# A change to a kernel

A Trainium2 kernel in Tile. Each change is traced through the code before it is run; then its result is given, and at the end why.

## The inputs

From the reference program:

~~~python
D_MODEL = 2048
BATCH = 1
SEQ = 256
DEPTH = 1
HEAD_DIM = 128
NORM_EPS = 1e-6
SB_HEADS = 8
SB_WIDTH = SB_HEADS * HEAD_DIM
SB_BLOCK = 128
CONV_WIDTH = 1024
CONV_KERNEL = 31
SGU_WIDTH = 1024
SGU_GROUPS = 8
SGU_CHUNK = 128
DIL_PATTERNS = ((128, 1), (512, 4), (2048, 16))
DIL_NGROUPS = 3
DIL_SLOTS = 8
DIL_WIDTH = DIL_SLOTS * HEAD_DIM
DIL_BLOCK = 128
N_BRANCH = 4
BRANCH_WIDTH = 1024
IN_SIZES = (SB_WIDTH, SB_WIDTH, SB_WIDTH, SB_WIDTH,
            CONV_WIDTH, CONV_WIDTH, CONV_WIDTH,
            SGU_WIDTH, SGU_WIDTH, SGU_WIDTH,
            DIL_NGROUPS * DIL_WIDTH, DIL_NGROUPS * DIL_WIDTH,
            DIL_WIDTH, DIL_WIDTH)
IN_WIDTH = 18432
kernel_name = "hybrid_sb_conv_sgu_dilated_block"
_first_inputs = setup_inputs
_narrow_inputs = setup_inputs
~~~

The reference program's inputs, by name, type and shape:

~~~text
x: float32 [1, 256, 2048]
norm_g: float32 [1, 2048]
w_in: float32 [1, 2048, 18432]
conv_w: float32 [1, 31, 1024]
conv_b: float32 [1, 1024]
conv_ln_g: float32 [1, 1024]
conv_ln_b: float32 [1, 1024]
sgu_ln_g: float32 [1, 1024]
sgu_ln_b: float32 [1, 1024]
sgu_w: float32 [1, 8, 128, 128]
sgu_b: float32 [1, 8, 128]
w_branch: float32 [1, 4, 1024, 2048]
w_gate: float32 [1, 2048, 8192]
b_gate: float32 [1, 8192]
w_out: float32 [1, 2048, 2048]
final_g: float32 [2048]
~~~

## The kernel

This version passes the check below.

~~~python
from contextlib import ExitStack
import numpy as np
import concourse.bass as bass
import concourse.tile as tile
from concourse import mybir
from concourse._compat import with_exitstack
F32 = mybir.dt.float32
F32R = mybir.dt.float32r
AF = mybir.ActivationFunctionType
ALU = mybir.AluOpType
AX = mybir.AxisListType
P = 128
S = 256
D = 2048
KD = D // P
BW = 1024
KB = BW // P
NH = 8
TAPS = 31
EPS = 1e-6
SCALE = 128 ** -0.5
NEG = -1.0e30
LOAD_AHEAD = 5
ADD_AHEAD = 4
SPLIT_AHEAD = 2
OFF = dict(a_q=0, a_k=1024, a_v=2048, a_g=3072, b_a=4096, b_b=5120, b_g=6144,
           c_u=7168, c_v=8192, c_g=9216, d_q=10240, d_k=13312, d_v=16384, d_g=17408)
BRANCH = dict(a=0, b=1, c=2, d=3)
def weight_plan():
    plan = []
    for n in ("b_a", "b_b", "b_g", "a_q", "a_k", "a_g", "c_u", "c_g", "d_g", "d_q", "d_k"):
        plan += [("in", OFF[n] // P + i) for i in range(24 if n in ("d_q", "d_k") else 8)]
    for n in ("d_v", "a_v", "c_v"):
        plan += [("inN", OFF[n] // 512 + c, q) for c in range(2) for q in range(4)]
    plan += [("gateN", g, q) for g in range(16) for q in range(4)]
    plan += [("brN", b, c, q) for b in range(4) for c in range(4) for q in range(2)]
    plan += [("out", c, q) for c in range(4) for q in range(4)]
    return plan
C_ID, C_ONE, C_SEL, C_NEGM, C_TRI = 0, 128, 256, 272, 656
C_K = 272
C_N = 784
V_NG, V_CW, V_CB, V_LG, V_LB = 0, 16, 264, 272, 280
V_N = 288
@with_exitstack
def hybrid_block(ctx: ExitStack, tc, w, x, xT, vec, bg, bgb, cst, dmask, sgu_wT, sgu_lg, sgu_lb, sgu_b, final_g, out):
    nc = tc.nc
    V, A, T = nc.vector, nc.scalar, nc.tensor
    cp = ctx.enter_context(tc.tile_pool(name="cst", bufs=1))
    big = ctx.enter_context(tc.tile_pool(name="big", bufs=1))
    s_p = ctx.enter_context(tc.tile_pool(name="s", bufs=4))
    ph_p = ctx.enter_context(tc.tile_pool(name="ph", bufs=2))
    v_p = ctx.enter_context(tc.tile_pool(name="v", bufs=1))
    st_p = ctx.enter_context(tc.tile_pool(name="st", bufs=6))
    hi_p = ctx.enter_context(tc.tile_pool(name="hi", bufs=3))
    lo_p = ctx.enter_context(tc.tile_pool(name="lo", bufs=3))
    ev_p = ctx.enter_context(tc.tile_pool(name="ev", bufs=2))
    qk_p = ctx.enter_context(tc.tile_pool(name="qk", bufs=4))
    so_p = ctx.enter_context(tc.tile_pool(name="so", bufs=5))
    sm2_p = ctx.enter_context(tc.tile_pool(name="ml", bufs=2))
    sm_p = ctx.enter_context(tc.tile_pool(name="sm", bufs=2))
    dr_p = ctx.enter_context(tc.tile_pool(name="dr", bufs=1, space=bass.MemoryType.DRAM))
    ps_x = ctx.enter_context(tc.tile_pool(name="psx", bufs=2, space=bass.MemoryType.PSUM))
    ps_n = ctx.enter_context(tc.tile_pool(name="psn", bufs=2, space=bass.MemoryType.PSUM))
    ps_t = ctx.enter_context(tc.tile_pool(name="pst", bufs=2, space=bass.MemoryType.PSUM))
    ps_s = ctx.enter_context(tc.tile_pool(name="pss", bufs=2, space=bass.MemoryType.PSUM))
    ctx.enter_context(tc.manual_schedule(engines={mybir.EngineType.PE, mybir.EngineType.Activation, mybir.EngineType.DVE, mybir.EngineType.SP}))
    index = {e: n for n, e in enumerate(weight_plan())}
    used = set()
    def split(hi, lo, src):
        A.activation(hi, src, AF.Copy)
        V.tensor_sub(lo, src, hi.bitcast(F32))
    def new_hi():
        return hi_p.tile([P, 2048], F32R, tag="hi", name="hi")
    def new_lo():
        return lo_p.tile([P, 2048], F32R, tag="lo", name="lo")
    def load(expect):
        used.add(expect)
        st = st_p.tile([P, 2048], F32, tag="st", name="st")
        nc.sync.dma_start(st[:], w[index[expect]])
        return st
    class Job:
        def __init__(self, src, mm, plus=None, post=None, keep=None, split=None, prev=None, size=1.0):
            self.src, self.mm, self.plus, self.post, self.keep, self.split = src, mm, plus, post, keep, split
            self.prev, self.size, self.cut = prev, size, False
        def do_load(self):
            src = self.src
            self.st = None if src is None else src() if callable(src) else load(src)
            self.other = load(self.plus) if self.plus is not None else None
            if self.keep is not None:
                self.keep(self.st)
        def do_add(self):
            if self.other is not None:
                if self.prev is not None and not self.prev.cut:
                    self.prev.do_lo()
                V.tensor_add(self.st[:], self.st[:], self.other[:])
        def do_hi(self):
            if self.split is None:
                self.hl = new_hi()[:], new_lo()[:]
                A.activation(self.hl[0], self.st[:], AF.Copy)
        def do_lo(self):
            if self.split is not None:
                if not self.cut:
                    self.hl = self.split(self.st)
            elif not self.cut:
                V.tensor_sub(self.hl[1], self.st[:], self.hl[0].bitcast(F32))
            self.cut = True
    prog, queue, calls = [], [], {}
    now, mains = [0], [0]
    def later(n, fn):
        t, left = now[0], n
        while left > 0 and t + 1 < len(prog):
            t += 1
            left -= prog[t].size
        calls.setdefault(max(t, now[0] + 1), []).append(fn)
    def when(ready, fn):
        if ready():
            fn()
        else:
            later(0.5, lambda: when(ready, fn))
    def step(n=1):
        for _ in range(min(n, len(queue))):
            prog.append(queue.pop(0))
    def put(job):
        prog.append(job)
        mains[0] += 1
        if mains[0] % 2 == 0:
            step()
    def run():
        n = len(prog)
        stages = ((LOAD_AHEAD, "do_load"), (SPLIT_AHEAD, "do_hi"), (ADD_AHEAD, "do_add"), (SPLIT_AHEAD, "do_lo"))
        begun = [0] * len(stages)
        while now[0] < n:
            t = now[0]
            for k, (ahead, name) in enumerate(stages):
                while begun[k] < min(n, t + ahead + 1):
                    getattr(prog[begun[k]], name)()
                    begun[k] += 1
            job = prog[t]
            job.mm(*job.hl)
            if job.post is not None:
                job.post()
            for fn in calls.pop(t, ()):
                fn()
            now[0] += 1
        while calls:
            for fn in calls.pop(now[0], ()):
                fn()
            now[0] += 1
    vec_sb = cp.tile([P, V_N], F32, name="vec_sb")
    nc.scalar.dma_start(vec_sb[:, 0:V_CW], vec[:, 0:V_CW])
    cst_sb = cp.tile([P, C_K], F32, name="cst_sb")
    warm = sm_p.tile([P, 2], F32, tag="rc", bufs=1, name="warm")
    nc.gpsimd.memset(warm[:], 1.0)
    A.activation(warm[:], warm[:], AF.Copy)
    ident = cst_sb[:, C_ID:C_ID + P]
    ones = cst_sb[:, C_ONE:C_ONE + P]
    def phase(name, dtype=F32):
        return ph_p.tile([P, 2048], dtype, tag="ph", name=name)
    def rsqrt(dst, src, n, shape):
        w = shape[1]
        sc = (so_p.tile([P, 2, w], F32, tag="so", name="rs") if w == S else
              ev_p.tile([P, 2, w], F32, tag=f"rs{w}", bufs=1, name="rs"))
        vp, sq = sc[:, 0, :], sc[:, 1, :]
        V.tensor_scalar(vp, src, 1.0 / n, EPS, op0=ALU.mult, op1=ALU.add)
        A.activation(sq, vp, AF.Sqrt)
        V.reciprocal(dst, sq)
        if shape[1] == 1:
            V.scalar_tensor_tensor(sq, dst, vp, dst, op0=ALU.mult, op1=ALU.mult)
        else:
            V.tensor_mul(sq, dst, dst)
            V.tensor_mul(sq, sq, vp)
        V.tensor_scalar(sq, sq, -0.5, 1.5, op0=ALU.mult, op1=ALU.add)
        V.tensor_mul(dst, dst, sq)
    xt = [phase(f"xt{i}")[:].rearrange("p (k t) -> p k t", k=KB) for i in range(2)]
    xuh = [s_p.tile([P, KB, S], F32R, tag="s", name=f"xuh{i}") for i in range(2)]
    xul = [s_p.tile([P, KB, S], F32R, tag="s", name=f"xul{i}") for i in range(2)]
    xhl = big.tile([P, KD, 2 * S], F32R, tag="xhl", name="xhl")
    rstd = sm_p.tile([P, S], F32, tag="mean", bufs=1, name="rstd")
    rstd_n = cp.tile([P, 2], F32, name="rstd_n")
    def load_x(k, n):
        nc.sync.dma_start(xt[k // 8][:, k % 8:k % 8 + n, :], xT[:, k:k + n, :])
    def norm_g(k):
        return vec_sb[:, V_NG + k:V_NG + k + 1]
    def split_x(k):
        h, l = xuh[k // 8][:, k % 8, :], xul[k // 8][:, k % 8, :]
        A.activation(h, xt[k // 8][:, k % 8, :], AF.Copy, scale=norm_g(k))
        V.scalar_tensor_tensor(l, xt[k // 8][:, k % 8, :], norm_g(k), h.bitcast(F32), op0=ALU.mult, op1=ALU.subtract)
    def h_squares():
        box["red"], rd2 = (so_p.tile([P, 2, S], F32, tag="so", name=n) for n in ("red", "rd2"))
        red = box["red"]
        for q in range(4):
            part = st_p.tile([P, 4, S], F32, tag="st", name="xsq")[:]
            A.activation(part, xt[q // 2][:, 4 * (q % 2):4 * (q % 2) + 4, :], AF.Square)
            V.tensor_reduce((red if q < 2 else rd2)[:, q % 2, :], part.rearrange("p k t -> p t k"),
                            axis=AX.X, op=ALU.add)
        V.tensor_add(red[:], red[:], rd2[:])
    def h_rms():
        red = box["red"]
        pst = ps_s.tile([P, 512], F32, tag="s", name="pst")
        T.matmul(pst[:, :S], ones, red[:, 0, :], start=True, stop=False)
        T.matmul(pst[:, :S], ones, red[:, 1, :], start=False, stop=True)
        rsqrt(rstd[:], pst[:, :S], float(D), [P, S])
    def h_split(q):
        for k in range(4 * q, 4 * q + 4):
            xk = xt[k // 8][:, k % 8, :]
            V.scalar_tensor_tensor(xk, xk, norm_g(k), rstd[:], op0=ALU.mult, op1=ALU.mult)
        ks = slice(4 * q, 4 * q + 4)
        split(xhl[:, ks, 0:S], xhl[:, ks, S:2 * S], xt[q // 2][:, 4 * (q % 2):4 * (q % 2) + 4, :])
    def h_rstd():
        psn = ps_s.tile([P, 512], F32, tag="s", name="psn")
        for b in range(2):
            T.matmul(psn[:, b:b + 1], rstd[0:1, b * P:(b + 1) * P], ones[0:1, 0:1], start=True, stop=True)
        V.tensor_copy(rstd_n[:], psn[:, 0:2])
    box = {}
    def mm_t(ps, weights, rhs):
        hi, lo = weights
        for k in range(KD):
            o = k * P
            def full(start, stop):
                T.matmul(ps[:], hi[:, o:o + P], rhs[:, k, :], start=start, stop=stop)
            def half():
                T.matmul(ps[:, 0:S], lo[:, o:o + P], rhs[:, k, 0:S], start=False, stop=False)
            if k < KD - 1:
                full(k == 0, False)
                half()
            else:
                half()
                full(False, True)
    def ft(name, i):
        return ("in", OFF[name] // P + i)
    def proj_t(e0, e1, hook, funcs=(None, None)):
        box = {}
        def mm(j):
            def fn(hi, lo):
                if j == 0:
                    box["dst"] = qk_p.tile([P, 2, S], F32, tag="qk", name="dst")
                box["ps"] = ps_t.tile([P, 512], F32, tag="t", name="ps")
                mm_t(box["ps"], (hi, lo), xhl)
            return fn
        def post(j):
            def fn():
                dst, ps = box["dst"], box["ps"]
                bt = ev_p.tile([P, S], F32, tag="bt", name="bt")
                A.activation(bt[:], ps[:, S:2 * S], AF.Copy)
                V.tensor_add(dst[:, j, :], ps[:, 0:S], bt[:])
                if funcs[j] is not None:
                    later(1, lambda: A.activation(dst[:, j, :], dst[:, j, :], funcs[j]))
                if j:
                    hook(dst)
            return fn
        for j, e in enumerate((e0, e1)):
            put(Job(e, mm(j), post=post(j)))
    def mm_n(ps, weights, k0, lh, first, last, tbs=(0, 1)):
        hi, lo = weights
        for kk in range(4):
            o = kk * 512
            for tb in tbs:
                st = first and kk == 0
                sp = last and kk == 3
                T.matmul(ps[tb][:], lh(k0 + kk, 0, tb), hi[:, o:o + 512], start=st, stop=False)
                T.matmul(ps[tb][:], lh(k0 + kk, 0, tb), lo[:, o:o + 512], start=False, stop=False)
                T.matmul(ps[tb][:], lh(k0 + kk, 1, tb), hi[:, o:o + 512], start=False, stop=sp)
    def n_banks(i, name):
        pool, tag = ((ps_n, "n"), (ps_t, "t"))[i % 2]
        return [pool.tile([P, 512], F32, tag=tag, name=name) for _ in range(2)]
    def x_lh(k, part, tb):
        return xhl[:, k, part * S + tb * P:part * S + (tb + 1) * P]
    def xu_lh(k, part, tb):
        return (xul if part else xuh)[k // 8][:, k % 8, tb * P:(tb + 1) * P]
    def first_job(q, expect, mm):
        def src():
            used.add(expect)
            st = st_p.tile([P, 2048], F32, tag="st", name="st")
            pieces = (4, 2, 1, 1)[q]
            n = 2048 // pieces
            for c in range(pieces):
                nc.sync.dma_start(st[:, c * n:(c + 1) * n], w[index[expect]][:, c * n:(c + 1) * n])
                if q == 0 and c < 2:
                    load_x(2 * c, 2)
                if q == 1:
                    load_x(4 + 4 * c, 4)
                if q == 2:
                    load_x(12, 4)
            return st
        def cut(st):
            n = 512 if q == 0 else 1024
            hi, lo = new_hi()[:], new_lo()[:]
            for o in range(0, 2048, n):
                for k in range(n // 512):
                    split_x(4 * q + o // 512 + k)
                split(hi[:, o:o + n], lo[:, o:o + n], st[:, o:o + n])
            return hi, lo
        return Job(src, mm, split=cut)
    sx = {}
    def make_sx():
        def pair(name):
            t = st_p.tile([P, 2, KB, P], F32, tag="st", name=name)
            return t[:, 0], t[:, 1]
        def quarter(q, k0, t0):
            V.tensor_add(q, xhl[:, k0:k0 + KB, t0:t0 + P].bitcast(F32), xhl[:, k0:k0 + KB, S + t0:S + t0 + P].bitcast(F32))
        def put(name, src):
            t = s_p.tile([P, 2, KB, P], F32R, tag="s", name=name)
            split(t[:, 0], t[:, 1], src)
            sx[name] = t
        def s1():
            a21, a22 = box["a21"], box["s1"] = pair("a2")
            quarter(a21, 0, P)
            quarter(a22, KB, P)
            V.tensor_sub(a22, a21, a22)
            put("s1", a22)
        def s2():
            a11, _ = box["a11"], box["a12"] = pair("a1")
            quarter(a11, 0, 0)
            V.tensor_sub(box["s1"], box["s1"], a11)
            put("s2", box["s1"])
        def s3():
            V.tensor_sub(box["a11"], box["a11"], box["a21"])
            put("s3", box["a11"])
        def n4():
            quarter(box["a12"], KB, 0)
            V.tensor_add(box["a12"], box["a12"], box["s1"])
            put("n4", box["a12"])
        for i, fn in enumerate((s1, s2, s3, n4)):
            later(i + 1, fn)
    def x_part(name):
        if name in ("a11", "a12", "a22"):
            k0, t0 = (0 if name == "a11" else KB), (P if name == "a22" else 0)
            return lambda k, part: xhl[:, k0 + k, part * S + t0:part * S + t0 + P]
        return lambda k, part: sx[name][:, part, k, :]
    def group(expect, sink, bias=None):
        box, ts, bs = {}, {}, {}
        def tile_of(c, h, j):
            return expect(c, 2 * h + j)
        def keep(name):
            t = box[name[1]] = so_p.tile([P, 512], F32, tag="so", name=name[1])
            A.activation(t[:], box[name[0]][:], AF.Copy)
        def done(tb, c, op, a, b, t):
            if op is not None:
                op(box[t][:], box[a][:], box[b][:])
            sink(tb, c, box[t], op is not None)
        def half(acc, name, j, src, plus=None, first=False, post=None, keep=None, prev=None):
            def mm(hi, lo):
                lh = x_part(name)
                if first and j == 0:
                    pool, tag = (ps_x, "x") if acc == "X" else (ps_n, "n")
                    ps = box[acc] = pool.tile([P, 512], F32, tag=tag, name=acc)
                    if bias is not None and acc != "Y":
                        r = bias + (8 if acc == "Z" else 0)
                        T.matmul(ps[:], sel[:, r:r + 1].to_broadcast([P, P]), bgr[:], start=True, stop=False)
                ps = box[acc]
                fresh = first and j == 0 and (bias is None or acc == "Y")
                for kk in range(4):
                    k, o = 4 * j + kk, kk * 512
                    for i, (part, w_) in enumerate(((0, hi), (0, lo), (1, hi))):
                        T.matmul(ps[:], lh(k, part), w_[:, o:o + 512], start=fresh and kk == i == 0,
                                 stop=j == 1 and kk == 3 and i == 2, skip_group_check=not first)
            return Job(src, mm, plus=plus, post=post if j else None, keep=keep, prev=prev, size=0.5)
        def held(j):
            return lambda: ts[j]
        V_ = V
        p1 = [half("X", "a11", j, tile_of(0, 0, j), first=True, keep=lambda st, j=j: ts.__setitem__(j, st),
                   post=lambda: keep(("X", "p1"))) for j in range(2)]
        p2 = [half("Y", "a12", j, tile_of(0, 1, j), first=True,
                   post=lambda: done(0, 0, V_.tensor_add, "Y", "p1", "p1")) for j in range(2)]
        p5 = [half("Z", "s1", j, held(j), plus=tile_of(1, 0, j), first=True, prev=p1[j],
                   post=lambda: keep(("Z", "p5"))) for j in range(2)]
        p6 = [half("X", "s2", j, held(j), plus=tile_of(1, 1, j), prev=p5[j],
                   post=lambda: keep(("X", "u2"))) for j in range(2)]
        p3 = [half("Z", "n4", j, tile_of(1, 1, j),
                   post=lambda: done(0, 1, V_.tensor_sub, "Z", "u2", "u2")) for j in range(2)]
        p7 = [half("X", "s3", j, tile_of(1, 0, j), plus=tile_of(1, 1, j),
                   post=lambda: done(1, 1, V_.tensor_sub, "p5", "X", "p5")) for j in range(2)]
        p4 = [half("X", "a22", j, held(j), plus=tile_of(0, 1, j), prev=p6[j],
                   post=lambda: done(1, 0, None, "X", "X", "X")) for j in range(2)]
        return p1 + p2 + p5 + p6 + p3 + p7 + p4
    g_dr = dr_p.tile([4, 2, P, D], F32, name="g_dr")
    y_dr = {b: dr_p.tile([P, KB, S], F32, name=f"y_dr_{b}") for b in BRANCH}
    m_dr = dr_p.tile([2, P, D], F32, name="m_dr")
    bgr = cp.tile([P, 512], F32R, name="bgr")
    sel = cp.tile([P, 16], F32R, name="sel")
    def gate_bias_load():
        b0, b1 = box["b0"], box["b1"] = [so_p.tile([P, 512], F32, tag="so", name=f"b{i}") for i in range(2)]
        nc.gpsimd.dma_start(b0[:], bg[0])
        nc.gpsimd.dma_start(b1[:], bg[1])
    def gate_bias():
        b0, b1 = box["b0"], box["b1"]
        V.tensor_add(b0[:], b0[:], b1[:])
        A.activation(sel[:], cst_sb[:, C_SEL:C_SEL + 16], AF.Copy)
        A.activation(bgr[:], b0[:], AF.Copy)
        V.tensor_sub(bgr[32:64, :], b0[32:64, :], bgr[32:64, :].bitcast(F32))
    def gate_group(b, cc):
        bi = BRANCH[b]
        def sink(tb, c, t, in_sbuf):
            def fn():
                g = t if in_sbuf else so_p.tile([P, 512], F32, tag="so", name="g")
                A.activation(g[:], t[:], AF.Sigmoid)
                o = (2 * cc + c) * 512
                nc.scalar.dma_start(g_dr[bi, tb, :, o:o + 512], g[:])
                stored.add((b, 2 * cc + c, tb))
            later(1, fn)
        return group(lambda c, q: ("gateN", bi * 4 + 2 * cc + c, q), sink, bias=bi * 2 + cc)
    def gate_plain(b, c):
        bi, acc = BRANCH[b], {}
        def fetch():
            acc["b"] = sm2_p.tile([P, 512], F32, tag="ml", name="bgb")
            o = c * 512
            nc.gpsimd.dma_start(acc["b"][:], bgb[bi, :, o:o + 512].to_broadcast([P, 512]))
        def mm(q):
            def fn(hi, lo):
                if q == 0:
                    acc["ps"] = n_banks(1, "psg")
                mm_n(acc["ps"], (hi, lo), 4 * q, x_lh, q == 0, q == 3)
            return fn
        def out_g():
            for tb in range(2):
                g = so_p.tile([P, 512], F32, tag="so", name="g")
                V.tensor_add(g[:], acc["ps"][tb][:], acc["b"][:])
                later(1, lambda tb=tb, g=g: out_s(tb, g))
        def out_s(tb, g):
            A.activation(g[:], g[:], AF.Sigmoid)
            nc.scalar.dma_start(g_dr[bi, tb, :, c * 512:(c + 1) * 512], g[:])
            stored.add((b, c, tb))
        for q in range(4):
            put(Job(("gateN", bi * 4 + c, q), mm(q), keep=(lambda st: fetch()) if q == 0 else None,
                    post=out_g if q == 3 else None))
    def v_plain(name, func, lh=None, pairs=None, scale=None, jobs=None):
        acc = {}
        def mm(c, q):
            def fn(hi, lo):
                if q == 0:
                    acc[c] = pairs[c]() if pairs else n_banks(1, "psv")
                mm_n(acc[c], (hi, lo), 4 * q, lh or x_lh, q == 0, q == 3)
            return fn
        def out_v(c):
            for tb in range(2):
                t = so_p.tile([P, 512], F32, tag="so", name="v")
                A.activation(t[:], acc[c][tb][:], func, scale=rstd_n[:, tb:tb + 1] if scale else 1.0)
                nc.gpsimd.dma_start(v_dr[name][:, tb, c * 512:(c + 1) * 512], t[:])
                stored.add((name, c, tb))
        for c in range(2):
            for q in range(4):
                e = ("inN", OFF[name] // 512 + c, q)
                if jobs is not None and c == 0:
                    prog.append(jobs(q, e, mm(c, q)))
                else:
                    put(Job(e, mm(c, q), post=(lambda c=c: out_v(c)) if q == 3 and not scale else None))
        return out_v
    v_dr = {n: dr_p.tile([P, 2, BW], F32, name=f"v_dr_{n}") for n in ("d_v", "a_v", "c_v")}
    stored = set()
    def load_v(name, h0):
        assert all((name, c, tb) in stored for c in range(2) for tb in range(2)), name
        v = v_p.tile([P, 2, 2 * P], F32, tag="v", name="v")
        nc.gpsimd.dma_start(v[:], v_dr[name][:, :, h0 * P:(h0 + 2) * P])
        return v
    def put_y(b, h, n, src):
        nc.gpsimd.dma_start(y_dr[b][:, h:h + n, :], src)
        stored.update((b, "y", h + k) for k in range(n))
    def marker(fn):
        prog.append(Job(None, lambda: None, split=lambda st: (), post=fn, size=0.0))
    def job_y(b, yhl):
        job = Job(None, lambda: None, split=lambda st: (), size=0.0)
        def fetch_y():
            assert all((b, "y", k) in stored for k in range(KB)), b
            yf = box["yf"] = st_p.tile([P, 2048], F32, tag="st", name="yf")
            nc.gpsimd.dma_start(yf[:], y_dr[b][:].rearrange("p k t -> p (k t)"))
        def cut(st):
            yhl.extend(phase(n, F32R) for n in ("yh", "yl"))
            split(yhl[0][:], yhl[1][:], box["yf"][:])
            return ()
        job.do_add, job.split = fetch_y, cut
        return job
    def branch(b, first=False, sink=None):
        bi = BRANCH[b]
        yhl, gs, ms, acc = [], {}, {}, {}
        def y_lh(k, part, tb):
            o = k * S + tb * P
            return yhl[part][:, o:o + P]
        def fetch(c):
            o = c * 512
            for tb in range(2):
                assert (b, c, tb) in stored, (b, c, tb)
                gs[c, tb] = so_p.tile([P, 512], F32, tag="so", name="gl")
                nc.gpsimd.dma_start(gs[c, tb][:], g_dr[bi, tb, :, o:o + 512])
                if not first:
                    ms[c, tb] = sm2_p.tile([P, 512], F32, tag="ml", name="ml")
                    nc.gpsimd.dma_start(ms[c, tb][:], m_dr[tb, :, o:o + 512])
        def mm(c, q):
            def fn(hi, lo):
                if q == 0:
                    acc[c] = n_banks(c if sink else 1, "psy")
                    if c == 0:
                        fetch(0)
                mm_n(acc[c], (hi, lo), 4 * q, y_lh, q == 0, q == 1)
            return fn
        def post(c):
            def fn():
                o = c * 512
                for tb in range(2):
                    g = gs[c, tb]
                    V.tensor_mul(g[:], acc[c][tb][:], g[:])
                    if not first:
                        V.tensor_add(g[:], g[:], ms[c, tb][:])
                    if sink is None:
                        nc.gpsimd.dma_start(m_dr[tb, :, o:o + 512], g[:])
                    else:
                        sink(c, tb, g)
                if c < 3:
                    fetch(c + 1)
            return fn
        prog.append(job_y(b, yhl))
        for c in range(4):
            for q in range(2):
                put(Job(("brN", bi, c, q), mm(c, q), post=post(c) if q else None))
    def xu_banks(pool, tag):
        return lambda: [pool.tile([P, 512], F32, tag=tag, name="psv") for _ in range(2)]
    nc.gpsimd.dma_start(vec_sb[:, V_CW:], vec[:, V_CW:])
    d_out = v_plain("d_v", AF.Copy, xu_lh, (xu_banks(ps_n, "n"), xu_banks(ps_x, "x")), True, first_job)
    a_out = v_plain("a_v", AF.Copy, xu_lh, (xu_banks(ps_t, "t"), xu_banks(ps_n, "n")), True)
    at = {0: lambda: nc.sync.dma_start(cst_sb[:], cst[:, 0:C_K]), 3: h_squares, 5: lambda: (h_rms(), h_split(0)),
          6: lambda: h_split(1), 7: lambda: h_split(2), 8: lambda: h_split(3), 9: h_rstd,
          10: lambda: d_out(0), 11: lambda: d_out(1), 12: lambda: a_out(0), 13: gate_bias_load,
          15: lambda: later(1, lambda: (a_out(1), gate_bias()))}
    for i, fn in at.items():
        prog[i].post = fn
    taps = [(i, lag) for i in range(8) for lag in range(TAPS)]
    def conv(n):
        for _ in range(min(n, len(taps))):
            i, lag = taps.pop(0)
            t = V_CW + i * TAPS + TAPS - 1 - lag
            wc = vec_sb[:, t:t + 1]
            dst, src = box["cv"][:, i, lag:S], box["glu"][:, i, 0:S - lag]
            if lag == 0:
                V.tensor_scalar(dst, src, wc, vec_sb[:, V_CB + i:V_CB + i + 1], op0=ALU.mult, op1=ALU.add)
            else:
                V.scalar_tensor_tensor(dst, src, wc, dst, op0=ALU.mult, op1=ALU.add)
    def b_unit(i):
        def hook(ab):
            def fn():
                if i == 0:
                    box["glu"], box["cv"] = (s_p.tile([P, KB, S], F32, tag="s", name=n) for n in ("glu", "cv"))
                V.tensor_mul(box["glu"][:, i, :], ab[:, 0, :], ab[:, 1, :])
                conv(5)
            later(1, fn)
            later(2, lambda: conv(5))
        proj_t(ft("b_a", i), ft("b_b", i), hook, (None, AF.Sigmoid))
    for i in range(8):
        b_unit(i)
    def d_begin():
        ph = [phase(f"ph_d{i}")[:] for i in range(2)]
        box["dmv"], box["pT"] = ph[0][:, 0:1152], ph[0][:, 1152:1536]
        es = [(ph[0][:, 1536:1920], ph[1][:, 0:768]), (ph[1][:, 768:1152], ph[1][:, 1152:1920])]
        box["es"] = [[e.rearrange("p (g t) -> p g t", g=3) for e in pair] for pair in es]
        nc.gpsimd.dma_start(box["dmv"], dmask)
    prog[18].post = (lambda f: lambda: (f and f(), d_begin()))(prog[18].post)
    def d_head(h, pair):
        h2 = h % 2
        sm_box = {}
        def scores(g, qk):
            e0, e1 = box["es"][h2]
            dmv = box["dmv"]
            if g == 0:
                sm_box["sm"] = sm_p.tile([P, 16], F32, tag="sm", name="sm")
            sm = sm_box["sm"]
            s = ps_s.tile([P, 512], F32, tag="s", name="s")
            T.matmul(s[:, 0:P], qk[:, 0, 0:P], qk[:, 1, 0:P], start=True, stop=True)
            T.matmul(s[:, P:P + S], qk[:, 0, P:S], qk[:, 1, :], start=True, stop=True)
            V.tensor_tensor_reduce(e0[:, g, :], s[:, 0:P], dmv[:, g * P:(g + 1) * P], 1.0, -3.0e38,
                                   op0=ALU.add, op1=ALU.max, accum_out=sm[:, g:g + 1])
            V.tensor_tensor_reduce(e1[:, g, :], s[:, P:P + S], dmv[:, 384 + g * S:384 + (g + 1) * S], 1.0, -3.0e38,
                                   op0=ALU.add, op1=ALU.max, accum_out=sm[:, 3 + g:4 + g])
            if g == 2:
                V.tensor_reduce(sm[:, 6:8], sm[:, 0:6].rearrange("p (b g) -> p b g", b=2), axis=AX.X, op=ALU.max)
                V.tensor_scalar(sm[:, 8:10], sm[:, 6:8], -SCALE, None, op0=ALU.mult)
                for b, e in enumerate((e0, e1)):
                    A.activation(e, e, AF.Exp, bias=sm[:, 8 + b:9 + b], scale=SCALE, accum_out=sm[:, 10 + b:11 + b])
                later(1, softmax)
        def softmax():
            sm = sm_box["sm"]
            V.reciprocal(sm[:, 12:14], sm[:, 10:12])
            for b, e in enumerate(box["es"][h2]):
                V.tensor_add(e[:, 0, :], e[:, 0, :], e[:, 1, :])
                V.tensor_add(e[:, 0, :], e[:, 0, :], e[:, 2, :])
                V.tensor_scalar(e[:, 0, :], e[:, 0, :], sm[:, 12 + b:13 + b], None, op0=ALU.mult)
            later(1, transpose)
        def transpose():
            e0, e1 = box["es"][h2]
            pp = ps_s.tile([P, 512], F32, tag="s", name="pp")
            T.transpose(pp[:, 0:P], e0[:, 0, :], ident)
            T.transpose(pp[:, P:2 * P], e1[:, 0, 0:P], ident)
            T.transpose(pp[:, 2 * P:3 * P], e1[:, 0, P:S], ident)
            A.activation(box["pT"], pp[:, 0:384], AF.Copy)
            later(1, values)
        def values():
            pT, sg, vd = box["pT"], pair["sg"], pair["v"]
            o = ps_s.tile([P, 512], F32, tag="s", name="o")
            T.matmul(o[:, 0:S], vd[:, 0, h2 * P:(h2 + 1) * P], pT[:, 0:S], start=True, stop=False)
            T.matmul(o[:, P:S], vd[:, 1, h2 * P:(h2 + 1) * P], pT[:, S:384], start=False, stop=True)
            V.tensor_mul(sg[:, h2, :], o[:, 0:S], sg[:, h2, :])
            if h2:
                put_y("d", h - 1, 2, sg[:])
        for g in range(3):
            def hook(qk, g=g):
                later(1, lambda: scores(g, qk))
                if h2 == 0 and g == 1:
                    pair["v"] = load_v("d_v", h)
                conv(4)
                later(1, lambda: conv(4))
            proj_t(ft("d_q", 8 * g + h), ft("d_k", 8 * g + h), hook)
    def bc8(ap):
        return ap.unsqueeze(1).to_broadcast([P, KB, S])
    def chan_red(src):
        red = ev_p.tile([P, S], F32, tag="bt", name="red")
        V.tensor_reduce(red[:], src.rearrange("p c t -> p t c"), axis=AX.X, op=ALU.add)
        return red
    def chan_sum(red):
        ps = ps_s.tile([P, 512], F32, tag="s", name="pcs")
        T.matmul(ps[:, 0:S], ones, red[:], start=True, stop=True)
        return ps
    def conv_norm():
        conv(len(taps))
        red = chan_red(box["cv"][:])
        later(1, lambda: conv_norm2(red))
    def conv_norm2(red):
        cv = box["cv"]
        pm = chan_sum(red)
        mean = sm_p.tile([P, S], F32, tag="mean", bufs=1, name="mean")
        A.activation(mean[:], pm[:, 0:S], AF.Copy, scale=1.0 / BW)
        V.tensor_sub(cv[:], cv[:], bc8(mean[:]))
        csq = s_p.tile([P, KB, S], F32, tag="s", name="csq")
        A.activation(csq[:], cv[:], AF.Square)
        later(1, lambda: conv_norm_r(csq))
    def conv_norm_r(csq):
        red = chan_red(csq[:])
        later(1, lambda: conv_norm3(red))
    def conv_norm3(red):
        cv = box["cv"]
        pv = chan_sum(red)
        rs = sm_p.tile([P, S], F32, tag="mean", bufs=1, name="rs")
        rsqrt(rs[:], pv[:, 0:S], float(BW), [P, S])
        V.tensor_mul(cv[:], cv[:], bc8(rs[:]))
        for i in range(8):
            A.activation(cv[:, i, :], cv[:, i, :], AF.Silu, bias=vec_sb[:, V_LB + i:V_LB + i + 1],
                         scale=vec_sb[:, V_LG + i:V_LG + i + 1])
        put_y("b", 0, KB, cv[:])
        make_sx()
    for h0 in range(0, NH, 2):
        pair = {}
        def hook(sg, pair=pair, h0=h0):
            pair["sg"] = sg
            conv(4)
            later(1, (lambda: conv(4)) if h0 < 6 else conv_norm)
        proj_t(ft("d_g", h0), ft("d_g", h0 + 1), hook, (AF.Silu, AF.Silu))
        d_head(h0, pair)
        if h0 == 6:
            for b in "ba":
                queue += gate_group(b, 0) + gate_group(b, 1)
        d_head(h0 + 1, pair)
    def b_gate(i):
        def hook(bg):
            cn = qk_p.tile([P, 2, S], F32, tag="qk", name="cn")
            nc.gpsimd.dma_start(cn[:], y_dr["b"][:, i:i + 2, :])
            def fn():
                V.tensor_mul(bg[:], bg[:], cn[:])
                put_y("b", i, 2, bg[:])
            later(3, fn)
        proj_t(ft("b_g", i), ft("b_g", i + 1), hook, (AF.Silu, AF.Silu))
    for c in range(4):
        gate_plain("d", c)
    for i in range(0, 8, 2):
        b_gate(i)
    branch("d", first=True)
    def a_begin():
        ph, pr = phase("ph_a")[:], phase("pr_a", F32R)[:]
        box["negm"], tri = ph[:, 0:384], ph[:, 384:512]
        box["zm"], box["sp"] = (ph[:, 512 + 768 * i:1280 + 768 * i].rearrange("p (j t) -> p j t", j=2) for i in range(2))
        box["sph"], box["spl"] = (pr[:, 256 + 768 * i:1024 + 768 * i].rearrange("p (j t) -> p j t", j=2)
                                  for i in range(2))
        box["heads"] = (0, 0)
        box["tri_r"], box["ones_r"] = pr[:, 0:P], pr[:, P:2 * P]
        nc.gpsimd.dma_start(ph[:, 0:512], cst[:, C_NEGM:C_NEGM + 512])
        def fn():
            A.activation(box["tri_r"], tri, AF.Copy)
            A.activation(box["ones_r"], ones, AF.Copy)
        later(3, fn)
    marker(a_begin)
    def a_pair(h0):
        pair = {}
        def scores(j, qk):
            zm, sp = box["zm"], box["sp"]
            box["heads"] = (h0, 1) if j == 0 else None
            z = ps_s.tile([P, 512], F32, tag="s", name="z")
            T.matmul(z[:, 0:S], qk[:, 1, 0:P], qk[:, 0, :], start=True, stop=True)
            T.matmul(z[:, S:384], qk[:, 1, P:S], qk[:, 0, P:S], start=True, stop=True)
            V.scalar_tensor_tensor(zm[:, j, :], z[:, 0:384], SCALE, box["negm"], op0=ALU.mult, op1=ALU.add)
            if j:
                A.activation(sp, zm, AF.Abs)
                A.activation(sp, sp, AF.Exp, scale=-1.0)
                A.activation(sp, sp, AF.Ln, bias=1.0)
                later(1, softplus)
        def softplus():
            sp = box["sp"]
            pair["v"] = load_v("a_v", h0)
            V.scalar_tensor_tensor(sp, box["zm"], 0.0, sp, op0=ALU.max, op1=ALU.add)
            A.activation(box["sph"], sp, AF.Copy)
            later(1, rest)
        def rest():
            V.tensor_sub(box["spl"], box["sp"], box["sph"].bitcast(F32))
            later(1, sums)
        def sums():
            zm, sph, spl, tri_r, ones_r = (box[n] for n in ("zm", "sph", "spl", "tri_r", "ones_r"))
            cs = [ps_s.tile([P, 512], F32, tag="s", name="cc") for j in range(2)]
            for j, c in enumerate(cs):
                T.matmul(c[:, 0:384], tri_r, sph[:, j, :], start=True, stop=False)
                T.matmul(c[:, P:S], ones_r, sph[:, j, S:384], start=False, stop=False)
                T.matmul(c[:, P:S], ones_r, spl[:, j, S:384], start=False, stop=False)
                T.matmul(c[:, 0:384], tri_r, spl[:, j, :], start=False, stop=True)
            for j, c in enumerate(cs):
                V.tensor_sub(zm[:, j, :], zm[:, j, :], c[:, 0:384])
            A.activation(zm, zm, AF.Exp)
            later(1, values)
        def values():
            zm, va, sg = box["zm"], pair["v"], pair["sg"]
            o = ps_s.tile([P, 512], F32, tag="s", name="o")
            for j in range(2):
                T.matmul(o[:, j * S:(j + 1) * S], va[:, 0, j * P:(j + 1) * P], zm[:, j, 0:S],
                         start=True, stop=False)
                T.matmul(o[:, j * S + P:(j + 1) * S], va[:, 1, j * P:(j + 1) * P], zm[:, j, S:384],
                         start=False, stop=True)
            V.tensor_mul(sg[:], o[:].rearrange("p (j t) -> p j t", j=2), sg[:])
            put_y("a", h0, 2, sg[:])
            box["heads"] = (h0 + 2, 0)
        proj_t(ft("a_g", h0), ft("a_g", h0 + 1), lambda sg: pair.update(sg=sg), (AF.Silu, AF.Silu))
        for j in range(2):
            def hook(qk, j=j):
                later(1, lambda: when(lambda: box["heads"] == (h0, j), lambda: scores(j, qk)))
            proj_t(ft("a_q", h0 + j), ft("a_k", h0 + j), hook)
    for h0 in range(0, NH, 2):
        a_pair(h0)
    v_plain("c_v", AF.Gelu_apprx_tanh)
    branch("b")
    def c_begin():
        swb = box["swb"] = phase("swb")[:].rearrange("p (a h t) -> p a h t", a=2, h=NH)
        lgb = box["lgb"] = phase("lgb")[:].rearrange("p (a c) -> p a c", a=2)
        nc.gpsimd.dma_start(swb[:, 0], sgu_wT)
        nc.gpsimd.dma_start(swb[:, 1], sgu_b.unsqueeze(0).to_broadcast([P, NH, P]))
        nc.gpsimd.dma_start(lgb[:, 0], sgu_lg.to_broadcast([P, BW]))
        nc.gpsimd.dma_start(lgb[:, 1], sgu_lb.to_broadcast([P, BW]))
        nc.gpsimd.affine_select(swb[:, 0], swb[:, 0], pattern=[[0, NH], [1, P]], compare_op=ALU.is_ge, fill=0.0,
                                base=0, channel_multiplier=-1)
        assert all(("c_v", c, tb) in stored for c in range(2) for tb in range(2))
        vc = box["vc"] = st_p.tile([P, 2, BW], F32, tag="st", name="vc")
        nc.gpsimd.dma_start(vc[:], v_dr["c_v"][:])
        later(2, c_norm)
    def c_norm():
        vc, lgb = box["vc"], box["lgb"]
        mv = sm_p.tile([P, 2, 2], F32, tag="mv", bufs=1, name="mv")
        bst = sm_p.tile([P, 2, 2, 6], F32, tag="bst", bufs=1, name="bst")
        rc = sm_p.tile([P, 2], F32, tag="rc", bufs=1, name="rc")
        for tb in range(2):
            for c in range(2):
                V.bn_stats(bst[:, tb, c, :], vc[:, tb, c * 512:(c + 1) * 512])
            V.bn_aggr(mv[:, tb, :], bst[:, tb, :, :])
        rsqrt(rc[:], mv[:, :, 1], 1.0, [P, 2])
        def apply(tb):
            V.tensor_scalar(vc[:, tb, :], vc[:, tb, :], mv[:, tb, 0:1], rc[:, tb:tb + 1],
                            op0=ALU.subtract, op1=ALU.mult)
            V.tensor_mul(vc[:, tb, :], vc[:, tb, :], lgb[:, 0, :])
            V.tensor_add(vc[:, tb, :], vc[:, tb, :], lgb[:, 1, :])
            nc.gpsimd.dma_start(v_dr["c_v"][:, tb], vc[:, tb])
            stored.add(("c_norm", tb))
        for tb in range(2):
            later(tb + 1, lambda tb=tb: apply(tb))
    marker(c_begin)
    def c_unit(i):
        def mix(ug):
            assert ("c_norm", 1) in stored
            if i % 2 == 0:
                box["vn"] = load_v("c_v", i)
            def fn():
                vc, swb, i2 = box["vn"], box["swb"], i % 2
                pz = ps_s.tile([P, 512], F32, tag="s", name="pz")
                for tb in range(2):
                    T.matmul(pz[:, tb * P:(tb + 1) * P], vc[:, tb, i2 * P:(i2 + 1) * P], swb[:, 0, i, :],
                             start=True, stop=True)
                zt = ev_p.tile([P, 2, P], F32, tag="bt", name="zt")
                V.tensor_add(zt[:], pz[:, 0:S].rearrange("p (b t) -> p b t", b=2),
                             swb[:, 1, i, :].unsqueeze(1).to_broadcast([P, 2, P]))
                V.tensor_mul(ug[:, 0, :], ug[:, 0, :], zt[:].rearrange("p b t -> p (b t)"))
                V.tensor_mul(ug[:, 0, :], ug[:, 0, :], ug[:, 1, :])
                put_y("c", i, 1, ug[:, 0:1, :])
                box["mixed"] = i + 1
            later(1 if i % 2 else 3, fn)
        proj_t(ft("c_u", i), ft("c_g", i), lambda ug: later(3, lambda: when(lambda: i % 2 or box.get("mixed", 0) >= i, lambda: mix(ug))), (AF.Gelu_apprx_tanh, AF.Silu))
    for i in range(8):
        c_unit(i)
    for c in range(4):
        gate_plain("c", c)
    step(len(queue))
    branch("a")
    mh, ml, held = [], [], {}
    def turn(c):
        if c == 0:
            mh.extend(s_p.tile([P, KB, S], F32R, tag="s", name=f"mh{i}") for i in range(2))
            ml.extend(s_p.tile([P, KB, S], F32R, tag="s", name=f"ml{i}") for i in range(2))
        for f0 in (0, 2):
            pt = ps_t.tile([P, 512], F32, tag="t", name="pt")
            for f in range(2):
                for tb in range(2):
                    o = f * S + tb * P
                    T.transpose(pt[:, o:o + P], held[c, tb][:, (f0 + f) * P:(f0 + f + 1) * P], ident)
            ks = slice(4 * (c % 2) + f0, 4 * (c % 2) + f0 + 2)
            src = pt[:].rearrange("p (f t) -> p f t", f=2)
            A.activation(mh[c // 2][:, ks, :], src, AF.Copy)
            V.tensor_sub(ml[c // 2][:, ks, :], src, mh[c // 2][:, ks, :].bitcast(F32))
    def sink_c(c, tb, g):
        held[c, tb] = g
        if tb:
            later(2, lambda: turn(c))
    branch("c", sink=sink_c)
    def out_begin():
        box["fg"] = st_p.tile([P, D], F32, tag="st", name="fg")
        nc.gpsimd.dma_start(box["fg"][:], final_g.to_broadcast([P, D]))
        box["r"] = [phase(f"r{i}") for i in range(2)]
        box["ss"] = sm_p.tile([P, 2, 4], F32, tag="ss", bufs=1, name="ss")
        box["wh"] = big.tile([P, 4, 2048], F32R, tag="xhl", name="wh")
        sq1 = sm_p.tile([P, 2], F32, tag="rc", bufs=1, name="sq1")
        A.activation(sq1[:], ones[:, 0:2], AF.Sqrt)
    def m_lh(k, part, tb):
        return (ml if part else mh)[k // 8][:, k % 8, tb * P:(tb + 1) * P]
    def finish(c, ps, tb):
        r, ss, fg = box["r"], box["ss"], box["fg"]
        cs = slice(c * 512, (c + 1) * 512)
        xr = qk_p.tile([P, 512], F32, tag="qk", name="xr")
        nc.gpsimd.dma_start(xr[:], x[tb * P:(tb + 1) * P, cs])
        V.tensor_add(xr[:], ps[tb][:], xr[:])
        sq = so_p.tile([P, 512], F32, tag="so", name="sq")
        A.activation(sq[:], xr[:], AF.Square, accum_out=ss[:, tb, c:c + 1])
        V.tensor_mul(r[tb][:, cs], xr[:], fg[:, cs])
    def store(tb):
        r, ss = box["r"], box["ss"]
        sr = sm_p.tile([P, 1], F32, tag="sr", bufs=2, name="sr")
        V.tensor_reduce(sr[:], ss[:, tb, :], axis=AX.X, op=ALU.add)
        rf = sm_p.tile([P, 1], F32, tag="rf", bufs=2, name="rf")
        rsqrt(rf[:], sr[:], float(D), [P, 1])
        for c in range(4):
            cs = slice(c * 512, (c + 1) * 512)
            if c == 3:
                A.activation(r[tb][:, cs], r[tb][:, cs], AF.Copy, scale=rf[:])
            else:
                V.tensor_scalar(r[tb][:, cs], r[tb][:, cs], rf[:], None, op0=ALU.mult)
            (nc.scalar if c % 2 else nc.sync).dma_start(out[tb * P:(tb + 1) * P, cs], r[tb][:, cs])
    acc, wts = {}, {}
    def out_mm(c, q):
        def fn(hi, lo):
            if q == 0:
                acc[c] = n_banks(c, "pso")
            mm_n(acc[c], (hi, lo), 4 * q, m_lh, q == 0, q == 3)
        return fn
    def last_split(q):
        def fn(st):
            hi, lo = box["wh"][:, q, :], (new_lo() if q < 2 else new_hi())[:]
            split(hi, lo, st[:])
            wts[q] = hi, lo
            return hi, lo
        return fn
    def last_mm(tb, q):
        def fn(*hl):
            if tb == q == 0:
                acc[3] = n_banks(1, "pso")
            mm_n(acc[3], wts[q], 4 * q, m_lh, q == 0, q == 3, tbs=(tb,))
        return fn
    for c in range(3):
        for q in range(4):
            prog.append(Job(("out", c, q), out_mm(c, q)))
        prog[-1].post = lambda c=c: [finish(c, acc[c], tb) for tb in range(2)]
    prog[-12].post = out_begin
    for tb in range(2):
        for q in range(4):
            prog.append(Job(("out", 3, q), last_mm(0, q), split=last_split(q)) if tb == 0 else
                        Job(None, last_mm(1, q), split=lambda st: ()))
        prog[-1].post = lambda tb=tb: (finish(3, acc[3], tb), store(tb))
    run()
    assert len(used) == len(index)
def _layouts(i):
    f = np.float32
    w_in, w_gate, w_br, w_out = (np.asarray(i[n])[0] for n in ("w_in", "w_gate", "w_branch", "w_out"))
    plan = weight_plan()
    w = np.empty((len(plan), P, 2048), f)
    for n, e in enumerate(plan):
        if e[0] == "in":
            m = w_in
            w[n] = m[:, e[1] * P:(e[1] + 1) * P].reshape(KD, P, P).transpose(1, 0, 2).reshape(P, 2048)
        else:
            m = {"inN": w_in, "gateN": w_gate, "out": w_out}[e[0]] if e[0] != "brN" else w_br[e[1]]
            c, q = e[-2:]
            m = m[q * 512:(q + 1) * 512, c * 512:(c + 1) * 512]
            w[n] = m.reshape(4, P, 512).transpose(1, 0, 2).reshape(P, 2048)
    x = np.ascontiguousarray(np.asarray(i["x"])[0])
    xT = np.ascontiguousarray(x.T.reshape(KD, P, S).transpose(1, 0, 2))
    def col(a, n):
        return np.asarray(a).reshape(n, P).T
    vec = np.concatenate([
        col(i["norm_g"], 16),
        np.asarray(i["conv_w"])[0].reshape(TAPS, KB, P).transpose(2, 1, 0).reshape(P, KB * TAPS),
        col(i["conv_b"], 8), col(i["conv_ln_g"], 8), col(i["conv_ln_b"], 8)], axis=1).astype(f, copy=False)
    r = np.arange(P)
    s, q = r[:, None], np.arange(S)[None, :]
    negm = np.concatenate([np.where(s < q, 0.0, NEG), np.where(s + P < q[:, P:], 0.0, NEG)], axis=1)
    sel = (r[:, None] == np.arange(16)) | (r[:, None] == np.arange(16) + 32)
    cst = np.concatenate([np.eye(P), np.ones((P, P)), sel, negm, r[:, None] >= r[None, :]], axis=1).astype(f)
    bg = np.zeros((2, P, 512), f)
    b_gate = np.asarray(i["b_gate"])[0].reshape(8, 2, 512)
    for o in (0, 32):
        bg[0, o:o + 8] = bg[0, o + 8:o + 16] = b_gate[:, 0]
        bg[1, o + 8:o + 16] = b_gate[:, 1]
    dm = []
    for t0, n in ((0, P), (P, S)):
        rel = (r[:, None] + t0) - np.arange(n)[None, :]
        for window, dil in ((128, 1), (512, 4), (2048, 16)):
            dm.append(np.where((rel >= 0) & (rel <= window) & (rel % dil == 0), 0.0, NEG))
    dmask = np.concatenate(dm, axis=1).astype(f)
    return dict(
        w=w, x=x, xT=xT, vec=np.ascontiguousarray(vec), bg=bg, bgb=np.asarray(i["b_gate"], f).reshape(4, 1, D), cst=np.ascontiguousarray(cst), dmask=dmask,
        sgu_wT=np.ascontiguousarray(np.asarray(i["sgu_w"])[0].transpose(2, 0, 1)),
        sgu_lg=np.asarray(i["sgu_ln_g"]).reshape(1, BW), sgu_lb=np.asarray(i["sgu_ln_b"]).reshape(1, BW),
        sgu_b=np.asarray(i["sgu_b"])[0], final_g=np.asarray(i["final_g"]).reshape(1, D))
def kernel(**inputs):
    import concourse.bacc as _bacc
    from concourse.bass_utils import run_bass_kernel_spmd as _run
    nc = _bacc.Bacc("TRN2", target_bir_lowering=False, num_devices=1)
    arrays, args = {}, []
    for name, a in _layouts(inputs).items():
        a = np.ascontiguousarray(a)
        arrays[f"in_{name}_dram"] = a
        args.append(nc.dram_tensor(f"in_{name}_dram", a.shape, mybir.dt.from_np(a.dtype), kind="ExternalInput").ap())
    args.append(nc.dram_tensor("out_0_dram", (S, D), F32, kind="ExternalOutput").ap())
    with tile.TileContext(nc, schedule_with_timeline_sim=True) as tc:
        hybrid_block(tc, *args)
    r = _run(nc, [arrays], core_ids=[0])
    return r.results[0]["out_0_dram"].reshape(1, S, D)
~~~

## The check

Each version is built for the chip and then run in the instruction-level simulator with its race detector on. The run must end, and the outputs must be finite and agree with the reference within bounds. A version can fail by a data race, a semaphore race, a deadlock, NaN or inf, wrong values, a read of memory that it has not written, or a refusal by the build. The simulator fills memory that was never written with NaN and refuses most reads of bytes that still belong to an earlier tile. Tile gives a tile its slot at its first write; tiles of one tag take their slots in the order in which the code first writes them, while other ready work may be reordered; a deadlock over slots is found when the kernel is built.

## Change 1, to the kernel above

~~~diff
--- before.py
+++ after.py
@@ -20,8 +20,9 @@
 EPS = 1e-6
 SCALE = 128 ** -0.5
 NEG = -1.0e30
+Y_AHEAD = 2
 LOAD_AHEAD = 5
-ADD_AHEAD = 4
+ADD_AHEAD = 3
 SPLIT_AHEAD = 2
 OFF = dict(a_q=0, a_k=1024, a_v=2048, a_g=3072, b_a=4096, b_b=5120, b_g=6144,
            c_u=7168, c_v=8192, c_g=9216, d_q=10240, d_k=13312, d_v=16384, d_g=17408)
@@ -320,8 +321,8 @@
             quarter(box["a12"], KB, 0)
             V.tensor_add(box["a12"], box["a12"], box["s1"])
             put("n4", box["a12"])
-        for i, fn in enumerate((s1, s2, s3, n4)):
-            later(i + 1, fn)
+        for i, fn in enumerate((s1, s2, n4, s3)):
+            later(2 * i + 2, fn)
     def x_part(name):
         if name in ("a11", "a12", "a22"):
             k0, t0 = (0 if name == "a11" else KB), (P if name == "a22" else 0)
@@ -463,14 +464,16 @@
             assert all((b, "y", k) in stored for k in range(KB)), b
             yf = box["yf"] = st_p.tile([P, 2048], F32, tag="st", name="yf")
             nc.gpsimd.dma_start(yf[:], y_dr[b][:].rearrange("p k t -> p (k t)"))
-        def cut(st):
+        def round_y():
             yhl.extend(phase(n, F32R) for n in ("yh", "yl"))
-            split(yhl[0][:], yhl[1][:], box["yf"][:])
-            return ()
-        job.do_add, job.split = fetch_y, cut
+            A.activation(yhl[0][:], box["yf"][:], AF.Copy)
+            job.hl = ()
+        def rest_y():
+            V.tensor_sub(yhl[1][:], box["yf"][:], yhl[0][:].bitcast(F32))
+        job.do_load, job.do_hi, job.do_lo, job.do_add = fetch_y, round_y, rest_y, lambda: None
         return job
     def branch(b, first=False, sink=None):
-        bi = BRANCH[b]
+        bi, alone = BRANCH[b], not queue
         yhl, gs, ms, acc = [], {}, {}, {}
         def y_lh(k, part, tb):
             o = k * S + tb * P
@@ -487,7 +490,7 @@
         def mm(c, q):
             def fn(hi, lo):
                 if q == 0:
-                    acc[c] = n_banks(c if sink else 1, "psy")
+                    acc[c] = n_banks(c if alone else 1, "psy")
                     if c == 0:
                         fetch(0)
                 mm_n(acc[c], (hi, lo), 4 * q, y_lh, q == 0, q == 1)
@@ -507,7 +510,7 @@
                 if c < 3:
                     fetch(c + 1)
             return fn
-        prog.append(job_y(b, yhl))
+        prog.insert(len(prog) - Y_AHEAD, job_y(b, yhl))
         for c in range(4):
             for q in range(2):
                 put(Job(("brN", bi, c, q), mm(c, q), post=post(c) if q else None))
@@ -628,10 +631,10 @@
         V.tensor_sub(cv[:], cv[:], bc8(mean[:]))
         csq = s_p.tile([P, KB, S], F32, tag="s", name="csq")
         A.activation(csq[:], cv[:], AF.Square)
-        later(1, lambda: conv_norm_r(csq))
+        later(2, lambda: conv_norm_r(csq))
     def conv_norm_r(csq):
         red = chan_red(csq[:])
-        later(1, lambda: conv_norm3(red))
+        later(2, lambda: conv_norm3(red))
     def conv_norm3(red):
         cv = box["cv"]
         pv = chan_sum(red)
@@ -737,7 +740,6 @@
     for h0 in range(0, NH, 2):
         a_pair(h0)
     v_plain("c_v", AF.Gelu_apprx_tanh)
-    branch("b")
     def c_begin():
         swb = box["swb"] = phase("swb")[:].rearrange("p (a h t) -> p a h t", a=2, h=NH)
         lgb = box["lgb"] = phase("lgb")[:].rearrange("p (a c) -> p a c", a=2)
@@ -793,10 +795,13 @@
         proj_t(ft("c_u", i), ft("c_g", i), lambda ug: later(3, lambda: when(lambda: i % 2 or box.get("mixed", 0) >= i, lambda: mix(ug))), (AF.Gelu_apprx_tanh, AF.Silu))
     for i in range(8):
         c_unit(i)
-    for c in range(4):
-        gate_plain("c", c)
+    gate_plain("c", 0)
+    gate_plain("c", 1)
+    branch("b")
+    gate_plain("c", 2)
     step(len(queue))
     branch("a")
+    gate_plain("c", 3)
     mh, ml, held = [], [], {}
     def turn(c):
         if c == 0:
~~~

### Trace

1. The hunks, in order.
 - Constants: `Y_AHEAD = 2` is new and `ADD_AHEAD` goes from 4 to 3. This moves the `other` tiles of tag "st".
 - `make_sx`: order s1, s2, n4, s3 at `later(2 * i + 2, fn)`, so 2, 4, 6, 8 units instead of 1 to 4. Tags "st" (pairs a2, a1) and "s".
 - `job_y`: fetch at load time, rounding in `do_hi`, rest in `do_lo`. Tags "st" and "ph".
 - `branch`: `alone` replaces `sink` in the bank choice (PSUM tags "n", "t"), and the job is inserted two places earlier.
 - `conv_norm2` and `conv_norm_r`: `later(1)` becomes `later(2)`.
 - Program order: `branch("b")` moves behind two c gates, and `gate_plain("c", 3)` goes behind `branch("a")`. Tag "ml", `stored`, queue lengths.

2. `make_sx` data. Does n4 before s3 change values? s2 leaves its result in `box["s1"]`. n4 writes only a12 and reads `box["s1"]`; s3 writes a11 and reads a21. Neither touches what the other reads, so the four results are the same in either order.

3. `make_sx` times. Let idx 0 be the second `d_g` job of h0 = 6.
 - `d_head(6)` gives idx 1 to 6 while the queue is still empty.
 - The queue is then filled and `d_head(7)` begins. Mains counted by `put` before it: 12 (v jobs) + 16 (b) + 42 (three head pairs) + 8 = 78, which is even.
 - So M7 = 7, M8 = 8, q1 = 9, M9 = 10, M10 = 11, q2 = 12, M11 = 13, M12 = 14, q3 = 15, M13 = 16. Here q1, q2 are `p1[0]`, `p1[1]` and q3 is `p2[0]`, each of size 0.5.
 - The hook runs at 0, `conv_norm` at 1, `conv_norm2` at 2, `conv_norm_r` at 4, `conv_norm3` and `make_sx` at 6.
 - s1, n = 2: idx 8. s2, n = 4: after 7, 8, 9, 10, 11 the remainder is 3, 2, 1.5, 0.5, -0.5, so idx 11. n4 falls at 13 and s3 at 16.
 - The first use of s1 is `p5[0]`, the fifth queue entry, after M16, so every `sx` name exists in time.

4. `make_sx` slots. Pool `st_p` has `bufs=6`. `pair` takes one st tile each: a2 in s1, a1 in s2. Does a slot exist at each first write? In step t the loop loads up to t+5, then issues hi(t+2), add(t+3), lo(t+2), the matmuls, and the calls. A plain st tile has its last access in `do_lo`, on VectorE. The tiles of `p1[0]` and `p1[1]` stay live as `ts[0]`, `ts[1]`: p5, p6 and p4 add into them later.
 - t = 8: idx 13 is loaded and lo(10) has freed its tile. Live: 9, 11, 12, 13. s1 writes a2: five.
 - t = 9: idx 14 is loaded, six; lo(11) frees one. Live: 9, 12, 13, 14, a2.
 - t = 10: idx 15 is loaded, six. lo(12) frees nothing, since idx 12 is `ts[1]`. Live: 9, 12, 13, 14, 15, a2.
 - t = 11: the load of idx 16 needs a slot and gets it from lo(13). Live: 9, 12, 14, 15, 16, a2, which is all six. In the calls of this step s2 runs `quarter(a11, 0, 0)`, a `V.tensor_add` that is the first write of a1 and needs a seventh.

5. Which release can serve a1? Idx 9 and 12 go free only after `p4`. Idx 14 goes at lo(14) in step 12, 15 at lo(15), 16 at lo(16), each a `V.tensor_sub` issued after s2's add. a2 is read by `V.tensor_sub(box["s1"], box["s1"], a11)` after that add, and by s3 at 16. Every release therefore follows the blocked instruction on VectorE. Can VectorE pass it? `tc.manual_schedule(engines={... DVE ...})` fixes that engine to the written order. Could idx 16 take its slot after a1? Tiles of one tag are first written in code order, and idx 16's load is written earlier in the same step. VectorE thus waits for a slot that only its own later instructions free.

6. Was the count sound before the diff? There `make_sx` ran at 4, s1 at 5 and s2 at 6. At t = 6, lo(8) is done and idx 11 is loaded: live 9, 10, 11 and a2, so a1 is the fifth. `ts[1]` (idx 12) is not yet loaded. The doubled delays move s2 to where both `ts` tiles and a full load window coincide.

7. `ADD_AHEAD = 3`. It holds each `other` one step longer. For the tail after the dump (53 queue steps taken of 56, so `p7[1]`, `p4[0]`, `p4[1]` remain), the count reaches six but each pending load is served by an add or lo of an earlier index, and neither needs the pending tile. Idx 9 to 16 have no `plus`, so step 4 does not depend on this constant.

8. `job_y`. Does the earlier `phase` write reach live `swb`? The last c_unit's mix ends about four units after its job, while the insertion sits 8 mains and 5 queue entries on, less two, and rounds two before that. `swb` is done by then. `job.hl = ()` is set in `round_y` before `job.mm(*job.hl)`, and `rest_y` follows the rounding in the stage order.

9. `alone` and PSUM. Branch b sees a non-empty queue and keeps tag "t", leaving "n" to the group's Y and Z. For branch a the queue is empty; only `p4` remains before it and uses X in tag "x". No bank of a live tile is taken.

10. Gates behind branches. `bgb` of `gate_plain("c", 3)` takes an "ml" slot during branch a and holds it until `out_g`. The branch's `ms` tiles then share one slot: each is read by its `tensor_add` before the next is needed, so this is slow but acyclic with slots taken from the free pool. `fetch(3)` of branch c comes six jobs after that gate is stored, so its assertion holds.

11. Weighing. The slot count in steps 4 and 5 does not depend on timing: it follows from the written order alone, so the cycle exists on every schedule and should surface while the kernel is scheduled, before any value is computed. The "ml" squeeze is a lesser risk and comes later. The forecast is a deadlock over "st" slots, at s2's first write of a1.

Verdict before the run: it deadlocks (chance of passing: 4 in 100).

### Result

The version deadlocked.

~~~text
DeadlockException: Deadlock detected!
Tile bgb_4744 (needed by I-4745, InstDMACopy from kernel.py::408) is waiting for a slot of tag 'ml' of pool 'ml' (bufs=2); all of that tag's slots are held by bgb_4319, bgb_4552.
Tile v_6460 (needed by I-6461, InstDMACopy from kernel.py::454) is waiting for a slot of tag 'v' (without tag= or offset=, a tile's tag is its name) of pool 'v' (bufs=1); all of that tag's slots are held by v_4020.
Tile a1_4361 (needed by I-4362, InstTensorTensor from kernel.py::301) is waiting for a slot of tag 'st' of pool 'st' (bufs=6); all of that tag's slots are held by a2_4229, st_3978, st_4135, st_4243, st_4263, st_4317.
If the tiles on a line above must be live at the same time, raise bufs= for their tag or give some of them another tag.
  line 942, in kernel: with tile.TileContext(nc, schedule_with_timeline_sim=True) as tc:
~~~

## Trying a fix

Steps 4 and 5 found this fault: `a1_4361` is the first write in s2, and `a2_4229` with five `st` tiles holds all six slots. The `ml` and `v` lines are likely followers of the stall. The repair must put s2 before idx 14 is loaded, so the spacing `later(2 * i + 2, fn)` is the line.

~~~diff
--- before.py
+++ after.py
@@ -323,5 +323,5 @@
             put("n4", box["a12"])
         for i, fn in enumerate((s1, s2, n4, s3)):
-            later(2 * i + 2, fn)
+            later(i + 1, fn)
     def x_part(name):
         if name in ("a11", "a12", "a22"):
~~~

With `make_sx` at 6, s1 falls at 7 and s2 at 8. There idx 9, 11, 12, 13 and a2 are live, so a1 is the sixth. Loads 14 and 15 are then served by lo(11) and lo(13), and s3 at 11 releases both pairs. The count is tight, with no slot to spare. A fault in the moved branches or in the `ml` slots behind them may still show, but their counts look acyclic, so a pass is likely. Chance of passing: 83 in 100.

The patched version passed the check.

The build ends and the simulated run agrees with the reference; the patched version was not run on a chip. The patch cures the fault and gives up the doubled spacing. "must put s2 before idx 14 is loaded" is false: at t = 9, with idx 14 loaded, lo(11) still leaves a1 the sixth slot. By the count, `later(1, ...)` in `conv_norm2` and `conv_norm_r` would also put s2 at 8. No run tested the other hunks alone.

## Why change 1 failed

VectorE is listed in `manual_schedule`, so a first write there cannot be served by a release that VectorE itself makes later in the written order, and here every release was of that kind. That rule comes from the code (`bufs=6`, the written order) and the check's slot rules. Before the change, s2 ran while only one tile was kept in `ts`, which left slots free. In the patched version both are loaded when s2 runs, but idx 12 is still one of the three tiles loaded ahead (11, 12, 13), so lo(10) leaves a slot for a1 and the cycle is removed, not hidden.

On a chip. The build stops while the instructions are being ordered, so no program exists and nothing reaches a chip.

The trace in hindsight. Steps 4 and 5 decided it, and their recount holds.

The "ml" line does not contradict the "slow but acyclic" of step 10. Its three `bgb` tiles are numbered before v_6460, the first `load_v` of "a_v", so they belong to `gate_plain("d", c)` and not to the `gate_plain("c", 3)` of step 10. The patched version keeps the branch and gate order of step 10, so that arrangement builds there. Nor do the `ADD_AHEAD` and `job_y` changes of steps 7 and 8 stop that version. Two details of the trace are off without effect: step 9 says that only `p4` remains before branch a, while `p7[1]` does too, as step 7 lists, and also uses tag "x"; and in step 10 `fetch(3)` comes six jobs after the gate's last job, five after its store.

To carry over. When a delayed callback that allocates from a shared tag is moved later, list the tiles of that tag live at its new step, including those kept for reuse, and check that a slot is free or that one is released by an instruction that does not itself wait for the callback's first write. On an engine kept in written order, every later instruction of that engine waits for it.
